# A change to a kernel

A Trainium2 kernel in raw Bass. Each change is traced through the code before it is run; then its result is given, and at the end why.

## The inputs

From the reference program:

~~~python
D_MODEL = 1024
BATCH = 1
SEQ = 256
DEPTH = 2
CHUNK = 64
Q_BLOCK = 128
CONV_WIDTH = 1024
CONV_GROUPS = 16
CONV_K = 3
MLA_HEADS = 16
QK_NOPE = 64
QK_ROPE = 32
V_DIM = 64
Q_LORA = 256
KV_LORA = 128
ROPE_THETA = 10000.0
N_BRANCH = 2
D_FF_DENSE = 2816
N_EXPERTS = 8
TOP_K = 2
D_FF_EXPERT = 1792
N_DENSE = (DEPTH + 1) // 2
N_MOE = DEPTH // 2
EPS = 1e-6
IN_SIZES = (CONV_WIDTH, CONV_WIDTH, CONV_WIDTH, Q_LORA, KV_LORA + QK_ROPE, N_BRANCH * D_MODEL)
IN_COLS = sum(IN_SIZES)
kernel_name = "hybrid_shortconv_mla_moe_trunk"
_drawn_inputs = setup_inputs
def setup_inputs(seed: int = 0) -> dict:
    key = jax.random.key(seed)
    ks = jax.random.split(key, 32)
    def nrm(k, shape, fan_in):
        return jax.random.normal(k, shape, jnp.float32) * (fan_in ** -0.5)
    def gain(k, shape):
        return 1.0 + 0.05 * jax.random.normal(k, shape, jnp.float32)
    x = jax.random.normal(ks[0], (BATCH, SEQ, D_MODEL), jnp.float32)
    offset = jax.random.randint(ks[1], (BATCH,), 0, 64, dtype=jnp.int32) * CHUNK
    positions = offset[:, None] + jnp.arange(SEQ, dtype=jnp.int32)[None, :]
    H = MLA_HEADS
    return {
        "x": x,
        "positions": positions,
        "norm_mix": gain(ks[2], (DEPTH, D_MODEL)),
        "w_in": nrm(ks[3], (DEPTH, D_MODEL, IN_COLS), D_MODEL),
        "b_gate": 0.02 * jax.random.normal(ks[4], (DEPTH, N_BRANCH * D_MODEL), jnp.float32),
        "conv_w": nrm(ks[5], (DEPTH, CONV_K, 1, CONV_WIDTH), CONV_K),
        "w_conv_out": nrm(ks[6], (DEPTH, CONV_WIDTH, D_MODEL), CONV_WIDTH),
        "norm_q": gain(ks[7], (DEPTH, Q_LORA)),
        "norm_kv": gain(ks[8], (DEPTH, KV_LORA)),
        "w_uq": nrm(ks[9], (DEPTH, Q_LORA, H * (QK_NOPE + QK_ROPE)), Q_LORA),
        "w_ukv": nrm(ks[10], (DEPTH, KV_LORA, H * (QK_NOPE + V_DIM)), KV_LORA),
        "w_attn_out": nrm(ks[11], (DEPTH, H * V_DIM, D_MODEL), H * V_DIM),
        "w_mix_out": nrm(ks[12], (DEPTH, D_MODEL, D_MODEL), D_MODEL),
        "norm_ffn": gain(ks[13], (DEPTH, D_MODEL)),
        "dense_w_gate": nrm(ks[14], (N_DENSE, D_MODEL, D_FF_DENSE), D_MODEL),
        "dense_w_up": nrm(ks[15], (N_DENSE, D_MODEL, D_FF_DENSE), D_MODEL),
        "dense_w_down": nrm(ks[16], (N_DENSE, D_FF_DENSE, D_MODEL), D_FF_DENSE),
        "router_w": nrm(ks[17], (N_MOE, D_MODEL, N_EXPERTS), D_MODEL),
        "moe_w_gate": nrm(ks[18], (N_MOE, N_EXPERTS, D_MODEL, D_FF_EXPERT), D_MODEL),
        "moe_w_up": nrm(ks[19], (N_MOE, N_EXPERTS, D_MODEL, D_FF_EXPERT), D_MODEL),
        "moe_w_down": nrm(ks[20], (N_MOE, N_EXPERTS, D_FF_EXPERT, D_MODEL), D_FF_EXPERT),
        "norm_final": gain(ks[21], (D_MODEL,)),
    }
def setup_inputs(seed=0):
    import zlib
    import numpy as np
    out = dict(_drawn_inputs(seed))
    spreads = {}
    factors = {'norm_q': 2.828, 'norm_kv': 3.466}
    for name, (base, spread) in spreads.items():
        noise = np.random.default_rng([zlib.crc32(name.encode()), seed]).standard_normal(out[name].shape)
        drawn = base * np.exp(spread * noise) if base else spread * noise
        out[name] = __import__('jax').numpy.asarray(drawn.astype(out[name].dtype))
    for name, factor in factors.items():
        out[name] = (out[name] * factor).astype(out[name].dtype)
    return out
~~~

## The kernel

This version passes the check below. Parts that the changes do not touch are left out, as marked.

~~~python
from contextlib import ExitStack
import concourse.bass as bass
import numpy as np
from concourse import mybir
F32 = mybir.dt.float32
F32R = mybir.dt.float32r
I32 = mybir.dt.int32
U32 = mybir.dt.uint32
ACT = mybir.ActivationFunctionType
ALU = mybir.AluOpType
AX = mybir.AxisListType.X
ds = bass.ds
P = 128
D = 1024
KC = D // P
S = 256
NT = S // P
DEPTH = 2
CHUNK = 64
CONV_K = 3
# ... lines 21 to 25 left out
LC = (Q_LORA + KV_LORA) // P
F_DENSE, F_EXPERT, EXPERTS = 2816, 1792, 8
# ... lines 28 to 40 left out
MIX = (0, MIXER + DENSE)
FFN = (MIXER, 2 * MIXER + DENSE)
# ... lines 43 to 61 left out
HN, HK = HALF // 2, HALF // P
GU_N = 2 * KC
STEPS = 2 * EXPERTS
ROUNDS = 2
RAW_SLOTS, W_SLOTS, SLOT_W = 12, 6, 1024
GRANULES = [(r, k, n) for r in range(ROUNDS) for k in range(STEPS + 1) for n in range(GU_N + HK)
# ... lines 68 to 91 left out
def build_trunk(nc, x, positions, norm_mix, w_in, b_gate, conv_w, w_conv_out, norm_q, norm_kv, w_uq, w_ukv,
# ... lines 93 to 95 left out
    with ctx:
        sizeof = 4
        at = [(nc.sbuf_base + 31) // 32 * 32]
        def place(name, shape, dt=F32):
            t = nc.alloc_sbuf_tensor_at(name, shape, dt, offset=at[0])
            at[0] += (int(np.prod(shape[1:])) * sizeof + 31) // 32 * 32
            return t
        def regions(*groups):
            start, end, got = at[0], at[0], []
            for group in groups:
                at[0] = start
                got += [place(*t) for t in group]
                end = max(end, at[0])
            at[0] = end
            return got
        def sem(name):
            return ctx.enter_context(nc.semaphore(name))
        raw = place("raw", [P, 2, 3, SLOT])
        w_hi = place("w_hi", [P, 3, SLOT], F32R)
        w_lo = place("w_lo", [P, 3, SLOT], F32R)
        h = place("h", [P, NT, D])
        aT_hi = place("aT_hi", [P, KC, S], F32R)
        aT_lo = place("aT_lo", [P, KC, S], F32R)
        ident = place("ident", [P, P])
        mask = place("mask", [P, 3 * P])
        cos = place("cos", [P, NT, RH])
        sin = place("sin", [P, NT, RH])
        COL_LAT_GAIN, COL_NORM = DEPTH * CONV_K * KC, DEPTH * (CONV_K * KC + LC)
# ... lines 124 to 131 stand in the diff
        small = place("small", [P, 64])
        sq_sum, var = small[:, 0:2], small[:, 2:4]
        rstd = [small[:, 42 + 2 * N:44 + 2 * N] for N in range(2 * DEPTH + 1)]
# ... lines 135 to 140 left out
        mixed, y_hi, y_lo = regions(
            [("mixed", [P, NT, D])],
            [("y_hi", [P, D], F32R), ("y_lo", [P, D], F32R)])
        gates, xn_hi, xn_lo = regions(
            [("gates", [P, NT, 2 * D])],
            [("xn_hi", [P, NT, D], F32R), ("xn_lo", [P, NT, D], F32R)])
# ... lines 147 to 153 stand in the diff
             ("hT_hi_buf", [P, HALF], F32R), ("hT_lo_buf", [P, HALF], F32R),
             ("rt", [P, NT, 11, EXPERTS]),
# ... lines 156 to 163 stand in the diff
        hT_hi, hT_lo = (b[:, 0:HC * S].rearrange("p (c s) -> p c s", s=S) for b in (hT_hi_buf, hT_lo_buf))
# ... lines 165 to 170 stand in the diff
        x_hiT, x_loT = (aT_hi, bT_hi), (aT_lo, bT_lo)
        rope_t = mixed[:, 0, :].rearrange("p (n h d) -> p n h d", n=4, h=HEADS)
        assert at[0] <= nc.sbuf_usable_end, at[0] - nc.sbuf_usable_end
        bank = [ctx.enter_context(nc.psum_tensor(f"bank{i}", [P, NB], F32)) for i in range(8)]
        B_QK, B_S, B_PT, B_O = 4, 5, 6, 7
        B_T = 4
        B_LAT, B_LT = 4, 6
        raw_in = [sem(f"raw_in{j}") for j in range(3)]
        hi_made = [sem(f"hi_made{j}") for j in range(3)]
        lo_made = [sem(f"lo_made{j}") for j in range(3)]
        used = [sem(f"used{j}") for j in range(3)]
        h_in = [sem(f"h_in{t}") for t in range(NT)]
        rows_in, gain_in, bias_in, router_in, pos_in = (sem(n) for n in (
            "rows_in", "gain_in", "bias_in", "router_in", "pos_in"))
        ident_made, consts_made, cols_tr, cols_made = (sem(n) for n in ("ident_made", "consts_made", "cols_tr", "cols_made"))
        sq_act, sq_dve, rstd_made, xs_made = (sem(n) for n in ("sq_act", "sq_dve", "rstd_made", "xs_made"))
        tr_made, tr_hi, tr_lo = (sem(n) for n in ("tr_made", "tr_hi", "tr_lo"))
        out_made, act_out, dve_out = sem("out_made"), [sem("act_out0"), sem("act_out1")], [sem("dve_out0"), sem("dve_out1")]
        lat_squared, lat_rstd_made, lat_scaled, lat_tr, lat_hi, lat_lo = (sem(n) for n in (
            "lat_squared", "lat_rstd_made", "lat_scaled", "lat_tr", "lat_hi", "lat_lo"))
        z_made, z_tr, z_in, b_tr, prod_made, prod_hi, prod_lo = (sem(n) for n in (
            "z_made", "z_tr", "z_in", "b_tr", "prod_made", "prod_hi", "prod_lo"))
        heads_ready, kv_act, qk_tr, qk_in, s_made, max_made, p_made, p_tr, p_in, o_made, o_in = (sem(n) for n in (
            "heads_ready", "kv_act", "qk_tr", "qk_in", "s_made", "max_made", "p_made", "p_tr", "p_in", "o_made", "o_in"))
        inv_made, gate_made, m_made = (sem(n) for n in ("inv_made", "gate_made", "m_made"))
        gu_made, silu_made, hid_made, hid_tr, hT_hi_made, hT_lo_made, h_new = (sem(n) for n in (
            "gu_made", "silu_made", "hid_made", "hid_tr", "hT_hi_made", "hT_lo_made", "h_new"))
        xn_hi_made, xn_lo_made, chosen_made, ranks_made, iota_made, flag_made, sel_made, x_hi_tr, x_lo_tr, x_hi_in, x_lo_in, selT_tr, selT_in, y_hi_made, y_lo_made, back_made = (
            sem(n) for n in ("xn_hi_made", "xn_lo_made", "chosen_made", "ranks_made", "iota_made", "flag_made", "sel_made", "x_hi_tr", "x_lo_tr",
                             "x_hi_in", "x_lo_in", "selT_tr", "selT_in", "y_hi_made", "y_lo_made", "back_made"))
# ... lines 201 to 208 stand in the diff
        B_XHI, B_XLO = (4, 5, 6, 7), (2, 3, 0, 1)
        B_BACK = (4, 5, 6, 7)
        OUTS = 1 + PAIRS
# ... lines 212 to 216 left out
        def wait_residual(eng, N):
            if N == 0:
                for t in range(NT):
                    eng.wait_ge(h_in[t], 16)
            elif N % 2:
                for t in range(NT):
                    wait_read(eng, N // 2, PAIRS - 1, t)
            else:
                eng.wait_ge(h_new, (4, 4 + 4 * EXPERTS)[N // 2 - 1])
# ... lines 226 to 231 left out
        def norm_gain_col(N, c):
            at_col = COL_NORM + (N % 2 * DEPTH + N // 2) * KC + c
            return cols[:, at_col:at_col + 1]
# ... lines 235 to 242 left out
                eng.wait_ge(used[j], MIX[L] + b + 1)
        def wait_pair_free(eng, L, pair, t):
            if pair >= 2:
# ... lines 246 to 251 stand in the diff
            kind, n, q = what
            if kind == "hidden":
                eng.wait_ge(e_hT_lo_made, 2 * (STEPS * r + n) + q + 1)
# ... lines 255 to 258 left out
            elif kind == "sel":
# ... lines 260 to 262 left out
        def second_round(eng, round_of, after=None):
# ... lines 264 to 271 left out
        def _(sp):
            loaded_reg = sp.alloc_register("loaded")
            def load(b, j, first, parts, settled=False):
# ... lines 275 to 280 left out
                if settled or b >= 2:
                    sp.wait_ge(lo_made[j], b - 1)
# ... lines 283 to 308 left out
            for L in range(DEPTH):
# ... lines 310 to 331 left out
                else:
                    def expert_loads(r):
                        for i in range(PER_ROUND * r, PER_ROUND * (r + 1)):
                            _, k, n = GRANULES[i]
                            if RAW_BEFORE[i] is None:
                                s = (i + RAW_SLOTS // 2) % RAW_SLOTS
                                sp.wait_ge(lo_made[s % 6 // 2], MIX[1] + (BLK_MIX, BLK_MIX + 1)[s < RAW_SLOTS // 2] + 1)
                            else:
                                sp.wait_ge(e_lo_made, RAW_BEFORE[i] + 1)
                            if n < GU_N:
                                w, c, col = (moe_w_gate, moe_w_up)[n // KC][0], n % KC, k % 2 * HALF
                                src = w[k // 2, c * P:(c + 1) * P, col:col + HALF]
                            else:
                                row = ((k - 1) % 2 * HK + n - GU_N) * P
                                src = moe_w_down[0][(k - 1) // 2, row:row + P, :]
                            sp.dma_start(raw_of(i), src).then_inc(e_raw_in[i % RAW_SLOTS], 16)
# ... lines 348 to 354 stand in the diff
        def _(pool):
            links = [0]
            def link(ins):
                links[0] += 1
                ins.then_inc(pool_link, 1)
                pool.wait_ge(pool_link, links[0])
            for t in range(NT):
                pool.dma_start(pos_i[:, t:t + 1], positions[0, t * P:(t + 1) * P].rearrange("(p o) -> p o", o=1)).then_inc(pos_in, 16)
            link(pool.memset(ident[:, :], 0.0))
            pool.affine_select(out=ident[:, :], in_=ident[:, :], compare_op=ALU.not_equal, fill=1.0, base=0,
                               pattern=[[-1, P]], channel_multiplier=1).then_inc(ident_made, 1)
# ... lines 366 to 369 left out
            pool.memset(lat_scale[:, 0:2], 1.0 / Q_LORA)
            pool.memset(lat_scale[:, 2:4], 1.0 / KV_LORA)
            inv_freq = np.float32(THETA) ** (-np.arange(0, ROPE, 2, dtype=np.float32) / np.float32(ROPE))
# ... lines 373 to 394 stand in the diff
                link(pool.tensor_tensor(lat_rstd, lat_var, minus_half, ALU.pow))
                pool.wait_ge(rstd_made, 2 * L + 1)
                for n in range(2):
                    pool.tensor_tensor(lat_rstd[:, 2 * n:2 * n + 2], lat_rstd[:, 2 * n:2 * n + 2], rstd[2 * L],
# ... lines 399 to 415 stand in the diff
                act.wait_ge(raw_in[j], raw_value(b, j, first))
                if settled or b >= 1:
                    act.wait_ge(used[j], b)
                act.activation(w_hi[:, j, 0:n], raw[:, b % 2, j, 0:n], ACT.Copy).then_inc(hi_made[j], 1)
            def his(L, b):
                first = MIX[L] if b < MIXER else FFN[L]
                for j in range(3 if b < MIXER else 2):
                    hi(MIX[L] + b, j, mixer_sizes(b)[j], first)
            def square_tile(N):
                wait_residual(act, N)
                act.activation(xs[:, 0, :], h[:, 0, :], ACT.Square, accum_out=sq_sum[:, 0:1]).then_inc(sq_act, 1)
            def transposed_hi(use, dst, banks=range(4)):
                for n in banks:
                    act.wait_ge(tr_made, 4 * use + n + 1)
                    act.activation(dst[:, 2 * n:2 * n + 2, :], bank[B_T + n][:, :].rearrange("p (c s) -> p c s", s=S),
                                   ACT.Copy).then_inc(tr_hi, 1)
            def residual_hi(N, use, halves):
                for n in (n for u in halves for n in (2 * u, 2 * u + 1)):
                    act.wait_ge(tr_made, 4 * use + n + 1)
                    for x in range(2):
                        last = act.activation(aT_hi[:, 2 * n + x, :], bank[B_T + n][:, x * S:(x + 1) * S], ACT.Copy,
                                              scale=norm_gain_col(N, 2 * n + x))
                    last.then_inc(tr_hi, 1)
            def out_copy(L, pair, dst):
                for t in range(NT):
                    wait_out(act, L, pair, t)
                    act.activation(dst(t), bank[2 * (pair % 2) + t][:, :], ACT.Copy,
                                   scale=rstd[2 * L][:, t:t + 1] if pair < PAIR_UQ else 1.0).then_inc(act_out[t], 1)
            def mixer(L):
# ... lines 445 to 466 left out
                for t in range(NT):
                    act.activation(mixed[:, t, LAT - ROPE:LAT], bank[B_LAT + t][:, LAT - ROPE:LAT], ACT.Copy,
                                   scale=rstd[2 * L][:, t:t + 1]).then_inc(lat_scaled, 1)
                act.wait_ge(lat_rstd_made, 2 * (L + 1))
                for t in range(NT):
                    for n, (a, b) in enumerate(((0, Q_LORA), (Q_LORA, Q_LORA + KV_LORA))):
                        act.activation(mixed[:, t, a:b], bank[B_LAT + t][:, a:b], ACT.Copy,
                                       scale=lat_rstd[:, 2 * n + t:2 * n + t + 1]).then_inc(lat_scaled, 1)
                for p in range(6):
# ... lines 476 to 481 left out
                    if p == 1:
                        for c in range(LC):
                            act.wait_ge(lat_tr, 2 * L + (1 if c < 2 else 2))
                            act.activation(lT_hi[:, c, :], bank[B_LT + c // 2][:, c % 2 * S:(c % 2 + 1) * S], ACT.Copy,
                                           scale=latent_gain_col(L, c)).then_inc(lat_hi, 1)
# ... lines 487 to 517 left out
                for n in range(HEADS + 3):
# ... lines 519 to 532 left out
                    if 2 <= n <= HEADS + 1:
# ... lines 534 to 536 left out
                        act.activation(pT[:, :], bank[B_PT][:, 0:3 * P], ACT.Copy).then_inc(p_in, 1)
# ... lines 538 to 553 left out
                if L == 0:
                    hi(B + MIXER, 0, SLOT, FFN[0])
                    residual_hi(1, 3, (0,))
                    hi(B + MIXER, 1, SLOT, FFN[0])
                    residual_hi(1, 3, (1,))
# ... lines 559 to 575 stand in the diff
                    act.activation(sg[:, t, :], bank[B_GU + t][:, 0:HB], ACT.Silu,
                                   scale=rstd[1][:, t:t + 1]).then_inc(silu_made, 1)
            def hidden_hi(fb):
                act.wait_ge(hid_tr, fb + 1)
                act.activation(hT_hi[:, :, :], bank[B_HT][:, :].rearrange("p (c s) -> p c s", s=S), ACT.Copy).then_inc(hT_hi_made, 1)
            def ffn_step(F, fb, first, ahead):
                hi(F - 1, 2, SLOT, first, True)
                hidden_hi(fb - 1)
                if ahead:
                    hi(F + 1, 0, SLOT, first, True)
                    silu(F, fb)
                    hi(F + 1, 1, SLOT, first, True)
            act.dma_start(rowc[0:COL_LAT_GAIN, :], conv_w.rearrange("l k o (c p) -> (l k o c) p", p=P)).then_inc(rows_in, 16)
            r = COL_LAT_GAIN
            for part in (norm_q, norm_kv, norm_mix, norm_ffn):
                n = DEPTH * part.shape[1] // P
# ... lines 592 to 599 stand in the diff
            act.wait_ge(rstd_made, 2)
            silu(F, 0)
            hi(F + 1, 1, SLOT, F, True)
# ... lines 603 to 605 left out
            hi(F + DENSE - 1, 2, SLOT, F, True)
            silu(F + DENSE - 1, DENSE - 1)
            hi(MIX[1], 0, LAT_SIZES[0], MIX[1])
# ... lines 609 to 620 stand in the diff
                               ACT.Copy).then_inc(x_hi_in, 1)
            def pair_lo(r, p, q, b):
                act.wait_ge(x_lo_tr, 4 * (EXPERTS // 2 * r + p) + q + 1)
                act.activation(x_loT[p % 2][:, 2 * q:2 * q + 2, :], bank[b][:, :].rearrange("p (c s) -> p c s", s=S),
                               ACT.Copy).then_inc(x_lo_in, 1)
            def sel_transposed(r, p, b):
                act.wait_ge(selT_tr, EXPERTS // 2 * r + p + 1)
                act.activation(selT[:, p % 2, :, :], bank[b][:, :].rearrange("p (x s) -> p x s", s=S), ACT.Copy).then_inc(selT_in, 1)
            def expert_silu(r, k):
                act.wait_ge(e_used, SEQ[r, k, KC - 1] + 1)
                if r or k:
                    act.wait_ge(e_hid_made, 2 * (STEPS * r + k))
                for u in range(2):
                    act.activation(sg_buf[:, u * HN:(u + 1) * HN], bank[B_GATE[u]][:, 0:HN], ACT.Silu).then_inc(e_silu_made, 1)
            def hidden_hi_half(r, k, q, b):
                act.wait_ge(e_hid_tr, 2 * (STEPS * r + k) + q + 1)
                c0, c1 = ((0, 4), (4, HK))[q]
                act.activation(hT_hi_buf[:, c0 * P:c1 * P], bank[b][:, 0:(c1 - c0) * P], ACT.Copy).then_inc(e_hT_hi_made, 1)
            def output_hi(r, e):
                act.wait_ge(e_used, SEQ[r, 2 * e + 2, GU_N + HK - 1] + 1)
                for u in range(2):
                    act.activation(y_hi[:, u * NB:(u + 1) * NB], bank[B_Y[u]][:, :], ACT.Copy).then_inc(y_hi_made, 1)
# ... lines 643 to 674 left out
        def _(dve):
            links = [0]
            def link(*ins):
                for i in ins:
                    links[0] += 1
                    i.then_inc(dve_link, 1)
                dve.wait_ge(dve_link, links[0])
            def lo(b, j, n):
                dve.wait_ge(hi_made[j], b + 1)
                dve.tensor_tensor(w_lo[:, j, 0:n], raw[:, b % 2, j, 0:n], w_hi[:, j, 0:n].bitcast(F32),
                                  ALU.subtract).then_inc(lo_made[j], 1)
# ... lines 686 to 688 left out
            def square_tile(N):
                wait_residual(dve, N)
                dve.tensor_tensor_reduce(out=xs[:, 1, :], in0=h[:, 1, :], in1=h[:, 1, :], scale=1.0, scalar=0.0,
# ... lines 692 to 698 stand in the diff
            def transposed_lo(use, dst, dst_hi, banks=range(4)):
                for n in banks:
                    dve.wait_ge(tr_hi, 4 * use + n + 1)
                    dve.tensor_tensor(dst[:, 2 * n:2 * n + 2, :], bank[B_T + n][:, :].rearrange("p (c s) -> p c s", s=S),
                                      dst_hi[:, 2 * n:2 * n + 2, :].bitcast(F32), ALU.subtract).then_inc(tr_lo, 1)
            def residual_lo(N, use, halves):
                for n in (n for u in halves for n in (2 * u, 2 * u + 1)):
                    dve.wait_ge(tr_hi, 4 * use + n + 1)
                    for x in range(2):
                        last = dve.scalar_tensor_tensor(out=aT_lo[:, 2 * n + x, :], in0=bank[B_T + n][:, x * S:(x + 1) * S],
                                                        scalar=norm_gain_col(N, 2 * n + x),
                                                        in1=aT_hi[:, 2 * n + x, :].bitcast(F32), op0=ALU.mult, op1=ALU.subtract)
                    last.then_inc(tr_lo, 1)
            def heads_of(t, d):
                return t.rearrange("p (h d) -> p h d", d=d)
            def rotary_table():
# ... lines 715 to 729 left out
                dve.tensor_scalar(ang[:, 1], ang[:, 0], 0.5, None, ALU.mult).then_inc(angle_made, 1)
# ... lines 731 to 741 left out
            def mixer(L):
# ... lines 743 to 863 left out
                for u in range(2):
                    for t in range(NT):
                        wait_out(dve, L, PAIR_ATT + u, t)
                        g_b, m = gates[:, t, D + u * NB:D + (u + 1) * NB], mixed[:, t, u * NB:(u + 1) * NB]
                        dve.tensor_tensor(g_b, g_b, bank[2 * ((PAIR_ATT + u) % 2) + t][:, :], ALU.mult).then_inc(dve_out[t], 1)
                        wait_read(dve, L, PAIR_ATT + u, t)
                        dve.tensor_tensor(m, m, g_b, ALU.add).then_inc(m_made, 1)
# ... lines 871 to 876 left out
                def add_mixed(u):
                    for t in range(NT):
                        wait_out(dve, L, PAIR_MIX + u, t)
                        part = h[:, t, u * NB:(u + 1) * NB]
                        dve.tensor_tensor(part, part, bank[2 * ((PAIR_MIX + u) % 2) + t][:, :], ALU.add).then_inc(dve_out[t], 1)
# ... lines 882 to 885 left out
                if L == 0:
                    lo(B + MIXER, 0, SLOT)
                    residual_lo(1, 3, (0,))
                    add_mixed(1)
# ... lines 890 to 905 stand in the diff
                    dve.scalar_tensor_tensor(out=hid[:, t, :], in0=bank[B_GU + t][:, HB:2 * HB], scalar=rstd[1][:, t:t + 1],
                                             in1=sg[:, t, :], op0=ALU.mult, op1=ALU.mult).then_inc(hid_made, 1)
            def hidden_lo(fb):
                dve.wait_ge(hT_hi_made, fb + 1)
                dve.tensor_tensor(hT_lo[:, :, :], bank[B_HT][:, :].rearrange("p (c s) -> p c s", s=S),
                                  hT_hi[:, :, :].bitcast(F32), ALU.subtract).then_inc(hT_lo_made, 1)
            def ffn_step(F, fb, ahead):
                lo(F - 1, 2, SLOT)
                hidden_lo(fb - 1)
                if ahead:
# ... lines 916 to 924 stand in the diff
            dve.wait_ge(rstd_made, 2)
            hidden(0)
            lo(F + 1, 1, SLOT)
# ... lines 928 to 932 left out
            hidden_lo(DENSE - 1)
            lo(MIX[1], 0, LAT_SIZES[0])
            lo(MIX[1], 1, LAT_SIZES[1])
# ... lines 936 to 986 stand in the diff
                dve.tensor_copy(flag[:, :], small[:, 41:42]).then_inc(flag_made, 1)
            def output_lo(E):
                for u in range(2):
                    dve.wait_ge(y_hi_made, 2 * E + u + 1)
                    dve.tensor_tensor(y_lo[:, u * NB:(u + 1) * NB], bank[B_Y[u]][:, :], y_hi[:, u * NB:(u + 1) * NB].bitcast(F32),
                                      ALU.subtract).then_inc(y_lo_made, 1)
            def add_output(E, e, q, b):
                dve.wait_ge(back_made, 4 * E + q + 1)
                part = h[:, q // 2, q % 2 * NB:(q % 2 + 1) * NB]
                dve.scalar_tensor_tensor(out=part, in0=bank[b][:, :], scalar=expert_gate[:, q // 2, e:e + 1],
                                         in1=part, op0=ALU.mult, op1=ALU.add).then_inc(h_new, 1)
            def expert_hidden(r, k):
                for u in range(2):
                    part = slice(u * HN, (u + 1) * HN)
                    dve.wait_ge(e_silu_made, 2 * (STEPS * r + k) + u + 1)
                    dve.tensor_tensor(hid_buf[:, part], sg_buf[:, part], bank[B_UP[u]][:, 0:HN], ALU.mult).then_inc(e_hid_made, 1)
            def hidden_lo_half(r, k, q, b):
                dve.wait_ge(e_hT_hi_made, 2 * (STEPS * r + k) + q + 1)
                c0, c1 = ((0, 4), (4, HK))[q]
# ... lines 1006 to 1020 stand in the diff
                        expert_lo(i)
                def between(k, n):
# ... lines 1023 to 1030 left out
                    if k % 4 == 1 and n == 4 and k < STEPS - 4:
                        dve.wait_ge(selT_tr, EXPERTS // 2 * r + k // 4 + 1)
                        choose(r, k // 4 + 1)
# ... lines 1034 to 1049 left out
        def _(pe):
            def product(dst, x_hi, x_lo, b_hi, b_lo, start, stop):
                pe.matmul(dst, x_hi, b_hi, start=start, stop=False)
                pe.matmul(dst, x_hi, b_lo, start=False, stop=False)
                return pe.matmul(dst, x_lo, b_hi, start=False, stop=stop)
            def tile(m, c, t):
                return m[:, c, t * P:(t + 1) * P]
# ... lines 1057 to 1277 left out
            for j in range(2):
                pe.wait_ge(tr_lo, 12 + 2 * j + 2)
                gate_up(F, 0, j, residual_half(0, 1) if j == 0 else None)
            ffn_step(F + 1, 1, True)
            with pe.Fori(2, DENSE) as i:
                ffn_step(F + i, i, False)
# ... lines 1284 to 1310 stand in the diff
                    for t in range(NT):
                        last = pe.matmul(bank[b][:, c * S:(c + 1) * S], src[:, t, (2 * q + c) * P:(2 * q + c + 1) * P],
                                         sel[:, t, :], start=t == 0, stop=t == 1)
                last.then_inc(made, 1)
            def transpose_sel(b):
                for x in range(2):
                    for t in range(NT):
                        last = pe.transpose(bank[b][:, x * S + t * P:x * S + (t + 1) * P], sel[:, t, x * P:(x + 1) * P].bitcast(F32),
                                            ident[:, :])
# ... lines 1320 to 1423 left out
~~~

## The check

Each version is built for the chip and then run in the instruction-level simulator with its race detector on. The run must end, and the outputs must be finite and agree with the reference within bounds. A version can fail by a data race, a semaphore race, a deadlock, NaN or inf, wrong values, a read of memory that it has not written, or a refusal by the build. The simulator fills memory that was never written with NaN and refuses most reads of bytes that still belong to an earlier tile.

## Change 1, to the kernel above

~~~diff
--- before.py
+++ after.py
@@ -124,8 +124,6 @@
         NCOL = COL_NORM + 2 * DEPTH * KC
         cols = place("cols", [P, NCOL])
         rwt = place("rwt", [P, KC * EXPERTS])
-        rw_hi = place("rw_hi", [P, KC * EXPERTS], F32R)
-        rw_lo = place("rw_lo", [P, KC * EXPERTS], F32R)
         expert_gate = place("expert_gate", [P, NT, EXPERTS])
         rope_k = place("rope_k", [P, 4, NT, RH])
         k_rope = place("k_rope", [P, NT, ROPE])
@@ -147,7 +145,7 @@
         xs, lT_hi, lT_lo = regions(
             [("xs", [P, NT, D])],
             [("lT_hi", [P, LC, S], F32R), ("lT_lo", [P, LC, S], F32R)])
-        (proj, zT, q, k, v, sg_buf, hid_buf, hT_hi_buf, hT_lo_buf, rt, gain, sel, selT, slot_no, token_slot, chosen, tri, ones, counts, flag, iota_i, ang, turns, rowc, pos_i, posf, freq) = regions(
+        (proj, zT, q, k, v, sg_buf, hid_buf, hT_hi_buf, hT_lo_buf, rt, gain, sel, selT, slot_no, token_slot, chosen, tri, ones, tri_r, ones_r, counts, flag, iota_i, ang, turns, rowc, pos_i, posf, freq) = regions(
             [("proj", [P, 3, NT, D]), ("zT", [P, KC, S])],
             [("q", [P, NT, HEADS * QK]), ("k", [P, NT, HEADS * QK]), ("v", [P, NT, HEADS * VD])],
             [("sg_buf", [P, HALF]), ("hid_buf", [P, HALF]),
@@ -156,8 +154,8 @@
              ("gain", [P, D]),
              ("sel", [P, NT, 2 * P], F32R),
              ("selT", [P, 2, 2, S], F32R),
-             ("slot_no", [P, S]), ("token_slot", [P, NT, EXPERTS]), ("chosen", [P, NT, EXPERTS]),
-             ("tri", [P, P]), ("ones", [P, P]), ("counts", [P, 8]), ("flag", [P, 1], I32), ("iota_i", [P, S], I32)],
+             ("slot_no", [P, S]), ("token_slot", [P, NT, EXPERTS]), ("chosen", [P, NT, EXPERTS], F32R),
+             ("tri", [P, P]), ("ones", [P, P]), ("tri_r", [P, P], F32R), ("ones_r", [P, P], F32R), ("counts", [P, 8]), ("flag", [P, 1], I32), ("iota_i", [P, S], I32)],
             [("ang", [P, 4, NT, RH]), ("turns", [P, 4, NT, RH]), ("rowc", [NCOL, P]),
              ("pos_i", [P, NT], I32), ("posf", [P, NT]), ("freq", [P, RH])])
         sg, hid = (b[:, 0:NT * HB].rearrange("p (t n) -> p t n", n=HB) for b in (sg_buf, hid_buf))
@@ -165,6 +163,7 @@
         raw_slot = raw[:, :, :, :].rearrange("p a j (u n) -> p (a j u) n", n=SLOT_W)
         hi_slot, lo_slot = (b[:, :, :].rearrange("p j (u n) -> p (j u) n", n=SLOT_W) for b in (w_hi, w_lo))
         acc = proj[:, 1, :, :].rearrange("p t (c s) -> p (t c) s", s=S)
+        hT = mixed[:, :, :].rearrange("p t (c s) -> p (t c) s", s=S)
         bT_hi, bT_lo, qkT, s_buf, p_buf, pT = regions(
             [("bT_hi", [P, KC, S], F32R), ("bT_lo", [P, KC, S], F32R)],
             [("qkT", [P, 2 * S]), ("s_buf", [P, 3 * P]), ("p_buf", [P, 3 * P]), ("pT", [P, 3 * P])])
@@ -201,8 +200,8 @@
         e_raw_in = [sem(f"e_raw_in{s}") for s in range(RAW_SLOTS)]
         e_hi_made, e_lo_made, e_used, e_silu_made, e_hid_made, e_hid_tr, e_hT_hi_made, e_hT_lo_made = (sem(n) for n in (
             "e_hi_made", "e_lo_made", "e_used", "e_silu_made", "e_hid_made", "e_hid_tr", "e_hT_hi_made", "e_hT_lo_made"))
-        logitsT_made, logitsT_in, logits_made, lmax_made, lexp_made, rw_hi_made, rw_lo_made, angle_made, sines_made = (sem(n) for n in (
-            "logitsT_made", "logitsT_in", "logits_made", "lmax_made", "lexp_made", "rw_hi_made", "rw_lo_made", "angle_made", "sines_made"))
+        logits_made, lmax_made, lexp_made, rw_scaled, hT_act, hT_dve, ones_made, angle_made, sines_made = (sem(n) for n in (
+            "logits_made", "lmax_made", "lexp_made", "rw_scaled", "hT_act", "hT_dve", "ones_made", "angle_made", "sines_made"))
         down_made, dve_link, pool_link, stored = (sem(n) for n in ("down_made", "dve_link", "pool_link", "stored"))
         B_GU, B_HT = 4, 6
         B_X, B_Y, B_GATE, B_UP = (2, 3), (0, 1), (4, 5), (6, 7)
@@ -246,6 +245,9 @@
                 wait_read(eng, L, pair - 2, t)
         def raw_of(i):
             return raw_slot[:, (i + RAW_SLOTS // 2) % RAW_SLOTS, 0:granule_width(GRANULES[i][2])]
+        def granule_scale(i):
+            n = GRANULES[i][2]
+            return norm_gain_col(3, n % KC) if n < GU_N else 1.0
         def w_of(slots, i):
             return slots[:, i % W_SLOTS, 0:granule_width(GRANULES[i][2])]
         def wait_x_read(eng, r, what):
@@ -348,7 +350,7 @@
                     expert_loads(0)
                     second_round(sp, expert_loads)
             for t in range(NT):
-                sp.wait_ge(xs_made, NT + t + 1)
+                sp.wait_ge(xs_made, t + 1)
                 sp.dma_start(out[0, t * P:(t + 1) * P, :], xs[:, t, :]).then_inc(stored, 16)
             sp.wait_ge(stored, 16 * NT)
         @block.gpsimd
@@ -373,22 +375,19 @@
             for n in range(RH):
                 last = pool.memset(freq[:, n:n + 1], float(inv_freq[n]))
             last.then_inc(consts_made, 1)
-            def norm_root(N, next_gain):
+            def norm_root(N):
                 pool.wait_ge(sq_act, N + 1)
                 pool.wait_ge(sq_dve, N + 1)
                 link(pool.tensor_scalar(var, sq_sum, 1.0 / D, EPS, ALU.mult, ALU.add))
                 pool.tensor_tensor(rstd[N], var, minus_half[:, 0:2], ALU.pow).then_inc(rstd_made, 1)
-                if next_gain is not None:
-                    pool.wait_ge(xs_made, NT)
-                    pool.dma_start(gain[:, :], next_gain.partition_broadcast(P)).then_inc(gain_in, 16)
-            norm_root(0, None)
+            norm_root(0)
             pool.dma_start(rwt[:, :].rearrange("p (c e) -> p c e", e=EXPERTS),
                            router_w[0].rearrange("(c p) e -> p c e", p=P)).then_inc(router_in, 16)
             pool.dma_start(gates[:, 0, :], b_gate[0].partition_broadcast(P)).then_inc(bias_in, 16)
             pool.dma_start(gates[:, 1, :], b_gate[0].partition_broadcast(P)).then_inc(bias_in, 16)
             for L in range(DEPTH):
                 if L:
-                    norm_root(2 * L, None)
+                    norm_root(2 * L)
                 pool.wait_ge(lat_squared, 4 * (L + 1))
                 link(pool.tensor_tensor(lat_var, lat_sq, lat_scale, ALU.mult))
                 link(pool.tensor_scalar(lat_var, lat_var, EPS, None, ALU.add))
@@ -399,17 +398,17 @@
                                        ALU.mult).then_inc(lat_rstd_made, 1)
                 pool.wait_ge(o_made, HEADS * (L + 1))
                 if L == 1:
-                    pool.dma_start(gain[:, :], norm_ffn[L].partition_broadcast(P)).then_inc(gain_in, 16)
-                    pool.iota(iota_i[:, :], pattern=[[1, S]], base=0, channel_multiplier=0).then_inc(iota_made, 1)
+                    pool.dma_start(gain[:, :], norm_final.partition_broadcast(P)).then_inc(gain_in, 16)
+                    pool.iota(iota_i[:, :], pattern=[[1, S]], base=1, channel_multiplier=0).then_inc(iota_made, 1)
                     link(pool.memset(ones[:, :], 1.0))
                     pool.affine_select(out=tri[:, :], in_=ones[:, :], compare_op=ALU.is_ge, fill=0.0, base=0,
                                        pattern=[[1, P]], channel_multiplier=-1).then_inc(iota_made, 1)
-                norm_root(2 * L + 1, None if L == 0 else norm_final)
+                norm_root(2 * L + 1)
                 if L == 0:
                     pool.wait_ge(m_made, 4)
                     for t in range(NT):
                         pool.dma_start(gates[:, t, :], b_gate[1].partition_broadcast(P)).then_inc(bias_in, 16)
-            norm_root(4, None)
+            norm_root(4)
         @block.scalar
         def _(act):
             def hi(b, j, n, first, settled=False):
@@ -559,17 +558,24 @@
                 else:
                     for i in range(2):
                         expert_hi(i)
-                    residual_hi(3, 7, (0,))
-                    for i in range(2, W_SLOTS):
+                    residual_copies((0, 1))
+                    for i in range(2, 5):
                         expert_hi(i)
-                    residual_hi(3, 7, (1,))
+                    square_tile(3)
+                    residual_copies((2,))
+                    expert_hi(5)
+            def residual_copies(banks):
+                for n in banks:
+                    act.wait_ge(tr_made, 28 + n + 1)
+                    act.activation(hT[:, 2 * n:2 * n + 2, :], bank[B_T + n][:, :].rearrange("p (c s) -> p c s", s=S),
+                                   ACT.Copy).then_inc(hT_act, 1)
             def expert_hi(i):
                 act.wait_ge(e_raw_in[i % RAW_SLOTS], 16 * (i // RAW_SLOTS + 1))
                 if W_BEFORE[i] is None:
                     act.wait_ge(used[i // 2], MIX[1] + BLK_MIX + 2)
                 else:
                     act.wait_ge(e_used, W_BEFORE[i] + 1)
-                act.activation(w_of(hi_slot, i), raw_of(i), ACT.Copy).then_inc(e_hi_made, 1)
+                act.activation(w_of(hi_slot, i), raw_of(i), ACT.Copy, scale=granule_scale(i)).then_inc(e_hi_made, 1)
             def silu(F, fb):
                 for t in range(NT):
                     act.wait_ge((gu_made, used[1])[t], (fb + 1, F + 1)[t])
@@ -592,8 +598,6 @@
                 act.dma_start(rowc[r:r + n, :], part.rearrange("l (c p) -> (l c) p", p=P)).then_inc(rows_in, 16)
                 r += n
             mixer(0)
-            act.wait_ge(router_in, 16)
-            act.activation(rw_hi[:, :], rwt[:, :], ACT.Copy).then_inc(rw_hi_made, 1)
             square_tile(1)
             F = FFN[0]
             hi(F + 1, 0, SLOT, F, True)
@@ -609,12 +613,12 @@
             hidden_hi(DENSE - 1)
             hi(MIX[1], 1, LAT_SIZES[1], MIX[1])
             mixer(1)
-            square_tile(3)
+            act.wait_ge(rstd_made, 4)
             for t in range(NT):
-                act.wait_ge(xs_made, t + 1)
-                act.activation(xn_hi[:, t, :], xs[:, t, :], ACT.Copy).then_inc(xn_hi_made, 1)
+                act.activation(xn_hi[:, t, :], h[:, t, :], ACT.Copy, scale=rstd[3][:, t:t + 1]).then_inc(xn_hi_made, 1)
             act.wait_ge(lmax_made, 1)
-            act.activation(rt[:, :, 5, 0:1], rt[:, :, 4, 0:1], ACT.Exp).then_inc(lexp_made, 1)
+            for t in range(NT):
+                act.activation(rt[:, t, 5, 0:1], rt[:, t, 4, 0:1], ACT.Exp, scale=rstd[3][:, t:t + 1]).then_inc(lexp_made, 1)
             def pair_hi(r, p, q, b):
                 act.wait_ge(x_hi_tr, 4 * (EXPERTS // 2 * r + p) + q + 1)
                 act.activation(x_hiT[p % 2][:, 2 * q:2 * q + 2, :], bank[b][:, :].rearrange("p (c s) -> p c s", s=S),
@@ -692,7 +696,7 @@
                                          op0=ALU.mult, op1=ALU.add, accum_out=sq_sum[:, 1:2]).then_inc(sq_dve, 1)
             def scale_tokens(N):
                 dve.wait_ge(rstd_made, N + 1)
-                dve.wait_ge(gain_in, 16 * (N - 2))
+                dve.wait_ge(gain_in, 16)
                 for t in range(NT):
                     dve.scalar_tensor_tensor(out=xs[:, t, :], in0=h[:, t, :], scalar=rstd[N][:, t:t + 1], in1=gain[:, :],
                                              op0=ALU.mult, op1=ALU.mult).then_inc(xs_made, 1)
@@ -890,16 +894,26 @@
                     lo(B + MIXER, 1, SLOT)
                     residual_lo(1, 3, (1,))
                 else:
-                    for i in range(2):
-                        expert_lo(i)
-                    residual_lo(3, 7, (0,))
-                    for i in range(2, 4):
+                    dve.wait_ge(iota_made, 2)
+                    link(dve.tensor_copy(slot_no[:, :], iota_i[:, :]))
+                    link(dve.tensor_scalar(iota_e[:, :, :], slot_no[:, 0:EXPERTS].unsqueeze(1).to_broadcast([P, NT, EXPERTS]),
+                                           -1.0, None, ALU.add))
+                    dve.tensor_copy(tri_r[:, :], tri[:, :]).then_inc(ones_made, 1)
+                    dve.tensor_copy(ones_r[:, :], ones[:, :]).then_inc(ones_made, 1)
+                    for i in range(4):
                         expert_lo(i)
                     add_mixed(1)
-                    residual_lo(3, 7, (1,))
+                    square_tile(3)
+                    dve.wait_ge(tr_made, 32)
+                    dve.tensor_copy(hT[:, 6:8, :], bank[B_T + 3][:, :].rearrange("p (c s) -> p c s", s=S)).then_inc(hT_dve, 1)
             def expert_lo(i):
                 dve.wait_ge(e_hi_made, i + 1)
-                dve.tensor_tensor(w_of(lo_slot, i), raw_of(i), w_of(hi_slot, i).bitcast(F32), ALU.subtract).then_inc(e_lo_made, 1)
+                if GRANULES[i][2] < GU_N:
+                    dve.scalar_tensor_tensor(out=w_of(lo_slot, i), in0=raw_of(i), scalar=granule_scale(i),
+                                             in1=w_of(hi_slot, i).bitcast(F32), op0=ALU.mult, op1=ALU.subtract).then_inc(e_lo_made, 1)
+                else:
+                    dve.tensor_tensor(w_of(lo_slot, i), raw_of(i), w_of(hi_slot, i).bitcast(F32),
+                                      ALU.subtract).then_inc(e_lo_made, 1)
             def hidden(fb):
                 for t in range(NT):
                     dve.wait_ge(silu_made, 2 * fb + t + 1)
@@ -916,9 +930,13 @@
                     lo(F + 1, 0, SLOT)
                     hidden(fb)
                     lo(F + 1, 1, SLOT)
+            lg, mx, ix, ixf, df, w1, w2 = (rt[:, :, n, :] for n in range(7))
+            iota_e, chose1, chose2 = (rt[:, :, n, :] for n in (8, 9, 10))
             mixer(0)
-            dve.wait_ge(rw_hi_made, 1)
-            dve.tensor_tensor(rw_lo[:, :], rwt[:, :], rw_hi[:, :].bitcast(F32), ALU.subtract).then_inc(rw_lo_made, 1)
+            dve.wait_ge(router_in, 16)
+            first = COL_NORM + (DEPTH + 1) * KC
+            dve.tensor_tensor(rwt[:, :].rearrange("p (c e) -> p c e", e=EXPERTS), rwt[:, :].rearrange("p (c e) -> p c e", e=EXPERTS),
+                              cols[:, first:first + KC].unsqueeze(2).to_broadcast([P, KC, EXPERTS]), ALU.mult).then_inc(rw_scaled, 1)
             square_tile(1)
             F = FFN[0]
             lo(F + 1, 0, SLOT)
@@ -936,51 +954,38 @@
             for t in range(NT):
                 add_down(t, 0)
             mixer(1)
-            square_tile(3)
-            scale_tokens(3)
-            lg, mx, ix, ixf, df, w1, w2, pick = (rt[:, :, n, :] for n in range(8))
-            iota_e, chose1, chose2 = (rt[:, :, n, :] for n in (8, 9, 10))
-            for i in range(4, W_SLOTS):
-                expert_lo(i)
-            dve.wait_ge(logitsT_made, 1)
-            dve.tensor_copy(hid[0:EXPERTS, 0, :], bank[2][0:EXPERTS, 0:S]).then_inc(logitsT_in, 1)
             dve.wait_ge(logits_made, 1)
-            link(*[dve.tensor_scalar(lg[:, t, :], bank[t][:, 0:EXPERTS], rstd[3][:, t:t + 1], None, ALU.mult) for t in range(NT)])
-            link(*[dve.memset(iota_e[:, :, n:n + 1], float(n)) for n in range(EXPERTS)])
+            link(*[dve.tensor_copy(lg[:, t, :], bank[2 + t][:, 0:EXPERTS]) for t in range(NT)])
             link(*[dve.max(mx[:, t, :], lg[:, t, :]) for t in range(NT)])
             link(*[dve.max_index(ix[:, t, :].bitcast(U32), mx[:, t, :], lg[:, t, :]) for t in range(NT)])
             link(dve.tensor_copy(ixf, ix.bitcast(U32)))
+            link(*[dve.tensor_tensor(chose, iota_e, ixf[:, :, n:n + 1].to_broadcast([P, NT, EXPERTS]), ALU.is_equal)
+                   for n, chose in enumerate((chose1, chose2))])
+            dve.tensor_tensor(chosen[:, :, :], chose1, chose2, ALU.add).then_inc(chosen_made, 1)
             dve.tensor_tensor(df[:, :, 0:1], mx[:, :, 1:2], mx[:, :, 0:1], ALU.subtract).then_inc(lmax_made, 1)
-            for t in range(NT):
-                dve.tensor_scalar(chose1[:, t, :], iota_e[:, t, :], ixf[:, t, 0:1], None, ALU.is_equal).then_inc(dve_link, 1)
-                dve.tensor_scalar(chose2[:, t, :], iota_e[:, t, :], ixf[:, t, 1:2], None, ALU.is_equal).then_inc(dve_link, 1)
-            links[0] += 2 * NT
-            dve.wait_ge(dve_link, links[0])
-            dve.tensor_tensor(chosen[:, :, :], chose1, chose2, ALU.add).then_inc(chosen_made, 1)
-            dve.wait_ge(lexp_made, 1)
-            link(dve.tensor_scalar(w1[:, :, 1:2], w1[:, :, 0:1], 1.0, None, ALU.add))
-            link(dve.reciprocal(w1[:, :, 2:3], w1[:, :, 1:2]))
-            link(dve.tensor_tensor(w1[:, :, 3:4], w1[:, :, 0:1], w1[:, :, 2:3], ALU.mult))
-            for t in range(NT):
-                link(dve.tensor_scalar(pick[:, t, :], iota_e[:, t, :], ixf[:, t, 0:1], w1[:, t, 2:3], ALU.is_equal, ALU.mult),
-                     dve.tensor_scalar(w2[:, t, :], iota_e[:, t, :], ixf[:, t, 1:2], w1[:, t, 3:4], ALU.is_equal, ALU.mult))
-                link(dve.tensor_tensor(expert_gate[:, t, :], pick[:, t, :], w2[:, t, :], ALU.add))
-            dve.wait_ge(iota_made, 2)
-            link(dve.tensor_copy(slot_no[:, :], iota_i[:, :]))
+            def split_tokens(t):
+                dve.wait_ge(xn_hi_made, t + 1)
+                dve.scalar_tensor_tensor(out=xn_lo[:, t, :], in0=h[:, t, :], scalar=rstd[3][:, t:t + 1],
+                                         in1=xn_hi[:, t, :].bitcast(F32), op0=ALU.mult, op1=ALU.subtract).then_inc(xn_lo_made, 1)
+            dve.wait_ge(rstd_made, 4)
+            split_tokens(0)
             dve.wait_ge(chosen_made, 1)
             dve.wait_ge(ranks_made, 1)
-            for t in range(NT):
-                link(dve.tensor_tensor(token_slot[:, t, :], chosen[:, t, :], bank[t][:, EXPERTS:2 * EXPERTS], ALU.mult))
-            link(dve.tensor_scalar(token_slot[:, :, :], token_slot[:, :, :], -1.0, None, ALU.add))
+            link(dve.tensor_tensor(token_slot[:, :, :], chosen[:, :, :].bitcast(F32),
+                                   bank[0][:, 0:NT * EXPERTS].rearrange("p (t e) -> p t e", e=EXPERTS), ALU.mult))
+            def gate_weights():
+                dve.wait_ge(lexp_made, NT)
+                link(dve.tensor_scalar(w1[:, :, 1:2], w1[:, :, 0:1], 1.0, None, ALU.add))
+                link(dve.reciprocal(w1[:, :, 2:3], w1[:, :, 1:2]))
+                link(dve.tensor_tensor(w1[:, :, 3:4], w1[:, :, 0:1], w1[:, :, 2:3], ALU.mult))
+                link(*[dve.tensor_scalar(w2[:, t, :], chose1[:, t, :], w1[:, t, 2:3], None, ALU.mult) for t in range(NT)])
+                link(*[dve.scalar_tensor_tensor(out=expert_gate[:, t, :], in0=chose2[:, t, :], scalar=w1[:, t, 3:4], in1=w2[:, t, :],
+                                                op0=ALU.mult, op1=ALU.add) for t in range(NT)])
             def choose(r, p):
                 for x in range(2):
                     for t in range(NT):
                         dve.tensor_scalar(sel[:, t, x * P:(x + 1) * P], slot_no[:, r * P:(r + 1) * P],
                                           token_slot[:, t, 2 * p + x:2 * p + x + 1], None, ALU.is_equal).then_inc(sel_made, 1)
-            def split_tokens():
-                for t in range(NT):
-                    dve.wait_ge(xn_hi_made, t + 1)
-                    dve.tensor_tensor(xn_lo[:, t, :], xs[:, t, :], xn_hi[:, t, :].bitcast(F32), ALU.subtract).then_inc(xn_lo_made, 1)
             def count_overflow():
                 link(dve.reduce_max(small[:, 40:41], counts[:, :], AX))
                 link(dve.tensor_scalar(small[:, 41:42], small[:, 40:41], float(P), None, ALU.is_gt))
@@ -1006,15 +1011,17 @@
                 dve.tensor_tensor(hT_lo_buf[:, c0 * P:c1 * P], bank[b][:, 0:(c1 - c0) * P],
                                   hT_hi_buf[:, c0 * P:c1 * P].bitcast(F32), ALU.subtract).then_inc(e_hT_lo_made, 1)
             def experts(r):
+                choose(r, 0)
                 if r == 0:
                     link(dve.tensor_copy(counts[:, :], bank[0][:, 2 * EXPERTS:3 * EXPERTS]))
-                choose(r, 0)
-                if r == 0:
-                    split_tokens()
+                    split_tokens(1)
                 for q, b in enumerate(B_XLO):
                     dve.wait_ge(x_lo_tr, 4 * (EXPERTS // 2 * r) + q + 1)
                     dve.tensor_copy(x_loT[0][:, 2 * q:2 * q + 2, :], bank[b][:, :].rearrange("p (c s) -> p c s", s=S)).then_inc(x_lo_in, 1)
                 if r == 0:
+                    for i in range(4, W_SLOTS):
+                        expert_lo(i)
+                    gate_weights()
                     count_overflow()
                 else:
                     for i in range(PER_ROUND, PER_ROUND + W_SLOTS):
@@ -1284,27 +1291,26 @@
             hidden_transposes(DENSE - 1)
             last_down(F + DENSE - 1, DENSE - 1)
             mixer(1)
-            pe.wait_ge(rw_lo_made, 1)
-            for c in range(KC):
-                if c == KC // 2:
+            pe.wait_ge(rw_scaled, 1)
+            for u in range(2):
+                if u:
                     residual_half(1, 1)()
-                pe.wait_ge(tr_lo, 28 + c // 2 + 1)
-                e8 = slice(c * EXPERTS, (c + 1) * EXPERTS)
-                last = product(bank[2][0:EXPERTS, 0:S], rw_hi[:, e8], rw_lo[:, e8], aT_hi[:, c, :], aT_lo[:, c, :],
-                               c == 0, c == KC - 1)
-            last.then_inc(logitsT_made, 1)
-            pe.wait_ge(logitsT_in, 1)
+                for c in range(4 * u, 4 * u + 4):
+                    if c < 6:
+                        pe.wait_ge(hT_act, c // 2 + 1)
+                    else:
+                        pe.wait_ge(hT_dve, 1)
+                    for t in range(NT):
+                        last = pe.matmul(bank[2 + t][:, 0:EXPERTS], tile(hT, c, t), rwt[:, c * EXPERTS:(c + 1) * EXPERTS],
+                                         start=c == 0, stop=c == KC - 1)
+            last.then_inc(logits_made, 1)
+            pe.wait_ge(ones_made, 2)
+            pe.wait_ge(chosen_made, 1)
+            pe.matmul(bank[0][:, 0:EXPERTS], tri_r[:, :], chosen[:, 0, :], start=True, stop=True)
+            pe.matmul(bank[0][:, EXPERTS:2 * EXPERTS], ones_r[:, :], chosen[:, 0, :], start=True, stop=False)
+            pe.matmul(bank[0][:, EXPERTS:2 * EXPERTS], tri_r[:, :], chosen[:, 1, :], start=False, stop=True)
             for t in range(NT):
-                last = pe.transpose(bank[t][:, 0:EXPERTS], hid[0:EXPERTS, 0, t * P:(t + 1) * P], ident[0:EXPERTS, 0:EXPERTS])
-            last.then_inc(logits_made, 1)
-            pe.wait_ge(chosen_made, 1)
-            pe.wait_ge(iota_made, 2)
-            ranks = slice(EXPERTS, 2 * EXPERTS)
-            pe.matmul(bank[0][:, ranks], tri[:, :], chosen[:, 0, :], start=True, stop=True)
-            pe.matmul(bank[1][:, ranks], ones[:, :], chosen[:, 0, :], start=True, stop=False)
-            pe.matmul(bank[1][:, ranks], tri[:, :], chosen[:, 1, :], start=False, stop=True)
-            for t in range(NT):
-                last = pe.matmul(bank[0][:, 2 * EXPERTS:3 * EXPERTS], ones[:, :], chosen[:, t, :], start=t == 0, stop=t == 1)
+                last = pe.matmul(bank[0][:, 2 * EXPERTS:3 * EXPERTS], ones_r[:, :], chosen[:, t, :], start=t == 0, stop=t == 1)
             last.then_inc(ranks_made, 1)
             def gather(r, p, q, b, src, made):
                 for c in range(2):
~~~

### Trace

1. Hunks in order.
 - `rw_hi`, `rw_lo` dropped. The third union group gains `tri_r`, `ones_r`, and `chosen` becomes F32R.
 - `hT` is a view of `mixed`. New semaphores: `rw_scaled`, `hT_act`, `hT_dve`, `ones_made`.
 - `granule_scale(i)` is added. SP waits `xs_made, t + 1`.
 - Pool: `norm_root` has no gain DMA, `gain` gets `norm_final` early, and iota has base 1.
 - ACT: `residual_copies`, earlier `square_tile(3)`, scaled `expert_hi`, `xn_hi` from `h`, and Exp with scale `rstd[3]`.
 - DVE: `gain_in` 16; early `slot_no`, `iota_e`, `tri_r`, `ones_r`; scaled `expert_lo`; `rwt` scaled in place; new routing; `split_tokens(t)`; `gate_weights`; the counts copy after `choose`.
 - PE: fp32 logits into banks 2 and 3, rank matmuls into bank 0.

2. Space. The third group in fp32 words: four buffers of 896 = 3584, `rt` to 3760, `gain` to 4784, `sel` to 5296, `selT` to 6320, `slot_no` to 6576, `token_slot` and `chosen` to 6608, `tri` to 6736, `ones` to 6864, `tri_r` to 6992, `ones_r` to 7120, `counts` and `flag` to 7136, `iota_i` to 7392. The first two groups take 8192 words, so the union does not grow, and 512 bytes are freed elsewhere.

3. Do the moved bytes hit live q, k or v? Pool writes `gain`, `iota_i`, `ones`, `tri` after `o_made, HEADS * (L + 1)`, when PE has issued and completed the last head's product. `iota_i` at 7136..7392 lies in v, read by those products. DVE writes `rt` (in k) and `slot_no` later still, after `iota_made` 2. Attention operands are finished; no overlap with live data is visible.

4. Is `hT` over `mixed` safe? ACT writes it after `tr_made` 29, 30, 31, DVE after 32. Transposes of `mixed` belong to an earlier use on the same PE queue, and DVE's additions into `mixed` precede the mix product. `y_hi`, `y_lo` share these bytes but wait on an `e_used` value that PE reaches after the logits. Chunks: bank 4+n holds chunks 2n and 2n+1, so ACT fills 0..5 and DVE 6, 7. PE waits `c // 2 + 1` = 1,1,2,2,3,3, then `hT_dve` 1. All match.

5. Could logits overwrite the last mix pair? Bank 2 was already written before `residual_half(1, 1)` in the passing text, when the last pair could be unread. The last pair occupies both banks of one parity, `2 * (pair % 2) + t`. If it were 2 and 3, the old write to bank 2 would have hit unread sums. So it sits in 0 and 1, and the previous pair in 2 and 3 was added into `h` for both t before the first half was transposed. `hT_act` 1 follows those transposes. Bank 3 is as free as bank 2. Bank 0 is written only after `chosen_made`, past `add_mixed(1)` on DVE.

6. PSUM groups. Logits: banks 2 and 3 hold one group each, start at c=0, stop at c=7. In bank 0 three groups follow in turn: columns 0:8 complete; 8:16 with start then an accumulate; 16:24 likewise. The Trainium skill's PSUM page says a start clears bits, not data, so finished columns survive. No two groups are open together in one bank. fp32 with fp32, F32R with F32R: operand dtypes pair up.

7. Deadlock around the new order? ACT: hi 0, 1; copies 0, 1; hi 2, 3, 4; `square_tile(3)`; copy 2; hi 5. DVE: iota work; lo 0..3; `add_mixed(1)`; `square_tile(3)`; `tr_made` 32. lo 3 needs hi 3, which ACT issues before waiting for `add_mixed(1)`. PE needs `hT_act` 2 before `residual_half(1, 1)`; those copies precede ACT's long wait. Pool's `norm_root(3)` needs `sq_act` 4 and `sq_dve` 4, both issued without needing `rstd_made` 4. There is no cycle.

8. Values of routing. `rwt` is multiplied by columns from `COL_NORM + 3*KC`; `norm_gain_col(3, c)` gives (1*2+1)*KC, the same. Logits lack rstd, but it is positive per token, so the order holds; Exp applies `scale=rstd[3][:, t:t + 1]` to the difference. The weight 1/(1+e) goes with `chose1`, e/(1+e) with `chose2`. `iota_e` is slot 1..8 minus 1 = 0..7. Rank is inclusive, so chosen tokens get 1.. and others 0; `slot_no` is 1..256, round 1 using 129..256. Zero matches nothing.

9. Gain folding. Granule n<16 covers row chunk n % 8, and its hi and lo both use `norm_gain_col(3, n % KC)`; the down granules get 1.0 and a plain subtract. `xn` is h times rstd with no gain. The product is unchanged algebraically.

10. Same-engine reads after writes on DVE: the VectorE page warns that the DRAIN does not protect them. `slot_no`, `iota_e`, `lg`, `mx`, `ix`, `ixf`, `chose1/2`, `token_slot`, `w1`, `w2`, `expert_gate` all pass through `link`; `chosen` passes through `wait_ge(chosen_made, 1)`; `tri_r`, `ones_r` go to PE via `ones_made` 2. `h` is covered by `wait_residual(dve, 3)`.

11. Semaphore totals. `xs_made` now reaches 2 only; SP waits 1 and 2. `gain_in` reaches 16 and is awaited at 16. `lexp_made` reaches 2 and is awaited at NT. `xn_lo_made` still reaches 2. The removed use-7 increments of `tr_lo` were awaited in the replaced PE loop, those of `tr_hi` in the removed `residual_lo(3, 7, ...)` calls on DVE; no other printed wait needs 32. Banks 4..7 are known drained through `hT_act` 3 and `hT_dve` 1.

12. The counts copy now follows `choose(0, 0)`. Can PE overwrite bank 0 first? The x_lo gather writes 2, 3, 0, 1 and each bank takes both t inside `gather`, which has no inner wait, so `xn_lo` of t=1 must be ready before the first. `split_tokens(1)` comes after the linked copy. That orders bank 0 for the gather. The bank and place of pair 0's `transpose_sel` are left out; bank 0 before the x_lo gather would be exposed, but nothing printed shows it.

13. Late `expert_lo(4)`, `(5)`: hi 5 and 6 increments exist already, and the x_lo gather needs no weights. The first 12 raw granules need no earlier lo of an expert granule. `gate_weights` precedes every `add_output` on DVE.

14. `xs` as square scratch earlier: it covers `lT_hi`, `lT_lo`, whose PE reads precede the last mix product that both engines wait for. `xn_hi` over `gates` is written after `rstd_made` 4, past DVE's gate reads.

15. No fault is established. The riskiest new access is the DVE read of `bank[0][:, 2 * EXPERTS:3 * EXPERTS]` after `choose`, closed for the gather by `split_tokens(1)` standing behind its `link`. The unseen `transpose_sel` bank leaves some doubt, with a race as the alternative. The forecast is a pass.

Verdict before the run: it passes the check (chance of passing: 80 in 100).

### Result

The version passed the check. It also gave the right result on a Trainium2 chip.

## Why change 1 passed

A near version failed with a data race:

~~~text
PsumBankConflict: PSUM bank conflict (core 0): PE WRITE(bank0) and the earlier DVE READ(bank0) both use PSUM bank 0, partitions 0-31, and nothing orders them: the earlier instruction is DVE instruction #641 and engine PE is only synchronized with DVE instructions through #640.
Prior Instruction I-7039 : DVE TensorCopy out=[dt.float32@counts_94_set:[[8, 128], [1, 8]]] in=[dt.float32@bank0_set+16:[[512, 128], [1, 8]]]  update:S[dve_link]++1
[cut]
~~~

From that version to this one:

~~~diff
--- before.py
+++ after.py
@@ -1014,6 +1014,6 @@
                 choose(r, 0)
                 if r == 0:
+                    link(dve.tensor_copy(counts[:, :], bank[0][:, 2 * EXPERTS:3 * EXPERTS]))
                     split_tokens(1)
-                    link(dve.tensor_copy(counts[:, :], bank[0][:, 2 * EXPERTS:3 * EXPERTS]))
                 for q, b in enumerate(B_XLO):
                     dve.wait_ge(x_lo_tr, 4 * (EXPERTS // 2 * r) + q + 1)
~~~

The weakest place is the overflow count. PE leaves it in `bank[0][:, 2 * EXPERTS:3 * EXPERTS]`, and DVE now copies it after `choose(r, 0)`, while PE is about to reuse bank 0 through `B_XLO` in `B_XHI, B_XLO = (4, 5, 6, 7), (2, 3, 0, 1)`.

Here the `link` around the copy makes DVE wait for it to complete, and `split_tokens(1)` comes afterwards. Its `xn_lo_made` increment therefore implies that the copy is done. The lo gather reads both tiles of the tokens, so PE's wait for that increment also protects the bank.

In the near version the two lines are swapped. The message names the copy, writing `counts`, as DVE instruction #641 and says that PE is synchronized only through #640. Instruction #640 is likely the `xn_lo` subtraction of `split_tokens(1)`, which stood directly before. The `link` could not help there: it holds DVE, not PE. The PE writer is named only as a write of bank 0, likely the lo gather.

The message applies the rule per bank, and the PSUM page says the same: two engines must be kept apart by bank and quadrant, not by address. The near version was not run on a chip by anything shown.

The trace in hindsight. The forecast was right. Step 12 decided it: it found the moved copy and closed it with `split_tokens(1)` behind the linked copy, exactly the order the near version breaks.

Among the parts that rest on left-out lines are PE's wait for `xn_lo` before the lo gather and the bank of `transpose_sel` in step 12, and the raw-slot reuse and the calls of `add_output` in step 13. The pass settles the open doubt of step 12: no unordered write of bank 0 remains ahead of the copy. The near message, with PE synchronized through #640, fits the assumed `xn_lo` wait but does not print it.

To carry over. When a PSUM read is moved later on its engine, find the increment that the next writer of that bank waits for, and check that the read stands before the compute instruction that carries that increment; a completion wait placed after the increment protects only the reader's own engine.
